# A change to a kernel

A Trainium2 kernel in raw Bass. Each change is traced through the code before it is run; then its result is given, and at the end why.

## The inputs

From the reference program:

~~~python
D_MODEL = 1024
BATCH = 1
SEQ = 256
DEPTH = 1
SC_WIDTH = D_MODEL // 4
SC_GROUPS = 4
SC_KERNEL = 3
SB_HEAD_DIM = 64
SB_HEADS = (D_MODEL // 4) // SB_HEAD_DIM
SB_WIDTH = SB_HEADS * SB_HEAD_DIM
SB_BLOCK = 128
SSM_INNER = D_MODEL // 2
SSM_HEAD_DIM = 64
SSM_HEADS = SSM_INNER // SSM_HEAD_DIM
SSM_GROUPS = 2
SSM_STATE = 64
SSM_CONV = 4
SSM_CHUNK = 256
SSM_CONV_DIM = SSM_INNER + 2 * SSM_GROUPS * SSM_STATE
N_BRANCH = 3
FFN_HIDDEN = -(-8 * D_MODEL // (3 * 256)) * 256
NORM_EPS = 1e-6
N_MOD = 6
PROJ_SIZES = (SC_WIDTH, SC_WIDTH, SC_WIDTH,
              SB_WIDTH, SB_WIDTH, SB_WIDTH,
              SSM_INNER, SSM_CONV_DIM, SSM_HEADS,
              D_MODEL, D_MODEL, D_MODEL)
IN_PROJ = sum(PROJ_SIZES)
MIX_WIDTH = D_MODEL
ATTN_WIDTH = MIX_WIDTH // 2
POOL_WIDTH = MIX_WIDTH - ATTN_WIDTH
N_HEADS = 8
HEAD_DIM = ATTN_WIDTH // N_HEADS
DILATED_BRANCHES = ((128, 1), (512, 4), (2048, 16))
MAX_SPAN = 2048
Q_BLOCK = 128
POOL_WINDOWS = (2, 4, 8, 16)
def setup_inputs(seed=0):
    out = dict(first_inputs(seed))
    for name, value in second_inputs(seed + 1).items():
        if name != "x":
            out[name + "_2"] = value
    return out
def setup_inputs(seed=0):
    import zlib
    import numpy as np
    out = dict(_drawn_inputs(seed))
    spreads = {}
    factors = {'ssm_conv_b': 8.0,
     'ssm_d': 6.394,
     'ssm_norm_w': 4.662,
     'b_ada_2': 5.412,
     'norm1_g_2': 5.341,
     'pool_scale_2': 3.599,
     'norm2_g_2': 3.697}
    for name, (base, spread) in spreads.items():
        noise = np.random.default_rng([zlib.crc32(name.encode()), seed]).standard_normal(out[name].shape)
        drawn = base * np.exp(spread * noise) if base else spread * noise
        out[name] = __import__('jax').numpy.asarray(drawn.astype(out[name].dtype))
    for name, factor in factors.items():
        out[name] = (out[name] * factor).astype(out[name].dtype)
    return out
~~~

## The kernel

This version passes the check below. Parts that the changes do not touch are left out, as marked.

~~~python
from contextlib import ExitStack
import numpy as np
import concourse.bass as bass
from concourse import mybir
ALU = mybir.AluOpType
ACT = mybir.ActivationFunctionType
F32 = mybir.dt.float32
F32R = mybir.dt.float32r
U32 = mybir.dt.uint32
X = mybir.AxisListType.X
P = 128
D = 1024
T = 256
NT = T // P
KC = D // P
UNIT = 2048
RING = 3
FB = 22
PAIRS = FB // 2
HEADS = 8
TOPK = 16
SLOTS = HEADS * TOPK
FEW = 4
GROUPS = NT * TOPK // FEW
EXPERTS_EACH = HEADS * NT * TOPK
EARLY_ROWS, LATE_ROWS = 10, 4
ROWS = EARLY_ROWS + LATE_ROWS
LATE_AT = 44
EPS = 1e-6
NEG = -1e30
ORDER = [("xbc", j) for j in range(3)] + [("sc", j) for j in range(3)] + [("qk", 0), ("qk", 1), ("v", 0)]
# ... lines 32 to 39 left out
AT = {name: n for n, name in enumerate(ORDER)}
UNITS = len(ORDER)
SPLIT0 = AT["gu", 0]
SPLITS = AT["wo2", 1] - SPLIT0
HALF = 3 * UNIT // 4
MODS = 48
MOD_EARLY = 8
MOD_FRONT = 28
MOD_READS = [8, 20, 48]
def DONE(kind, j):
    return AT[kind, j] + 1
def row_before(n):
    if n < LATE_AT:
        return n - EARLY_ROWS
    return n - ROWS if n >= LATE_AT + LATE_ROWS else -1
ROW_OF, USE_OF = [], []
# ... lines 56 to 61 left out
def gelus_through(n):
    last = EXPERTS_EACH - FEW
    return n // 2 + 1 if n < last else last // 2 + n - last + 1
SMALL = {}
_at = 0
for _name, _n in (("c", 8), ("c2", 8), ("mod_b", 96), ("g_pre_mix", 8), ("g_pre_ffn", 8), ("g_post_mix", 8),
                  ("g_post_ffn", 8), ("norm1", 8), ("norm2", 8), ("ssm_b", 6), ("ssm_w", 24), ("sc_w", 6),
                  ("ssm_norm", 4), ("pool_scale", 4), ("ssm_d", 4), ("dt_b", 8), ("a_log", 8), ("w_dt", 64),
                  ("ident", P), ("tri", P), ("ones", P), ("suffix", P),
                  ("pool_w", 512), ("keys", 256), ("sb_keep", 384), ("sb_bias", 384), ("ssm_bias", 384),
                  ("dist", 384), ("count", 384),
# ... lines 73 to 75 left out
SMALL_N = _at
def build(nc, stream, mod_w, small, x, band, final_g, experts, out):
    with ExitStack() as ctx:
        start = {}
        def sb(name, n, dt=F32):
            start[name] = nc.sbuf_base
            return ctx.enter_context(nc.sbuf_tensor(name, [P, n], dt))
        def sem(name):
            return ctx.enter_context(nc.semaphore(name))
        def rounded(name, host, at, *dims):
            t = nc.alloc_sbuf_tensor_at(name, [P, int(np.prod(dims))], F32R, offset=start[host] + 4 * at)
            return cut(t, 0, *dims)
        def cut(t, at, *dims):
            n = int(np.prod(dims))
            v = t[:, at:at + n]
            if len(dims) == 2:
                return v.rearrange("p (a b) -> p a b", a=dims[0])
            if len(dims) == 3:
                return v.rearrange("p (a b c) -> p a b c", a=dims[0], b=dims[1])
            return v
# ... lines 96 to 107 left out
        mT = mT_flat[:, :].rearrange("p (k t) -> p k t", k=KC)
        diag = sb("diag", D)
        gate_row = sb("gate_row", D)
        spare = sb("spare", UNIT)
# ... lines 112 to 117 left out
        ps = ctx.enter_context(nc.psum_tensor("ps", [P, 8, 512], F32))
        BM, BX = 2, 7
        B3 = 3
        def c_(name, a=0, b=None):
            lo, hi = SMALL[name]
            return sm[:, lo + a:(hi if b is None else lo + b)]
# ... lines 124 to 128 left out
        def mod_place(m):
            if 2 <= m < 5:
                return cut(gate_area, (m - 2) * UNIT, UNIT)
            if 5 <= m < MOD_EARLY:
                return cut(areaB, (m - 5) * UNIT, UNIT)
            return cut(mod_ring, (m % 2) * UNIT, UNIT)
        def early_bank(j):
            return (BM, BX, BM, BM)[j]
        def sum_place(m):
            if m < MOD_EARLY:
                return m % 4
            return m % 8 if m < MOD_FRONT else m % 2
        def mod_arrived(m):
            if m < MOD_EARLY:
                return mod_early_in[m], 16
            return mod_in[m % 2], 16 * ((m - MOD_EARLY) // 2 + 1)
# ... lines 145 to 182 left out
        spread_w = [cut(mod_sum, n * FEW * P, FEW, P) for n in range(2)]
        final_row = diag[:, :]
        sv = cut(mT_flat, 0, 4, TOPK)
        si = cut(mT_flat, 64, 4, TOPK).bitcast(U32)
# ... lines 187 to 200 left out
        unit_done = sem("unit_done")
        dve_step, act_step = sem("dve_step"), sem("act_step")
        c_silu = sem("c_silu")
        sq_sum, mean_sq, root = sem("sq_sum"), sem("mean_sq"), sem("root")
        xn_ready, x_T, col_ready, hT_act, hT_dve = (sem("xn_ready"), sem("x_T"), sem("col_ready"), sem("hT_act"),
                                                    sem("hT_dve"))
        evac = sem("evac")
        diag_ready, row_mm, row_ready = sem("diag_ready"), sem("row_mm"), sem("row_ready")
        dt_mm, dt_lin, dt_exp, dt_one, dt_log, a_exp, a_ready = (
            sem("dt_mm"), sem("dt_lin"), sem("dt_exp"), sem("dt_one"), sem("dt_log"), sem("a_exp"), sem("a_ready"))
        conv_done, xbc_ready = sem("conv_done"), sem("xbc_ready")
        sb_z, sb_log, sb_lk, sb_sum, sb_arg, sb_att, sb_out, sb_y = (
            sem("sb_z"), sem("sb_log"), sem("sb_lk"), sem("sb_sum"), sem("sb_arg"), sem("sb_att"), sem("sb_out"),
            sem("sb_y"))
        acs_mm, dec_arg, dec_exp, xs_T, x_tok_ready, bc_mm, w_ready, y_mm = (
            sem("acs_mm"), sem("dec_arg"), sem("dec_exp"), sem("xs_T"), sem("x_tok_ready"), sem("bc_mm"),
            sem("w_ready"), sem("y_mm"))
        ysq_ready, ysum_mm, yms, yroot, yc_ready, ya_ready = (
            sem("ysq_ready"), sem("ysum_mm"), sem("yms"), sem("yroot"), sem("yc_ready"), sem("ya_ready"))
        merged = sem("merged")
        res_done = sem("res_done")
        silu_done, hid_ready, hid_step = sem("silu_done"), sem("hid_ready"), sem("hid_step")
        hi_ready = sem("hi_ready")
        lo_dve, lo_pool = sem("lo_dve"), sem("lo_pool")
        hTh_act, hT_lo = sem("hTh_act"), sem("hT_lo")
        at_s, at_max, at_exp, at_p, at_T, at_pT, at_pv, at_o = (
            sem("at_s"), sem("at_max"), sem("at_exp"), sem("at_p"), sem("at_T"), sem("at_pT"), sem("at_pv"),
            sem("at_o"))
        at_read = sem("at_read")
        pool_mm, pool_ev, pool_out, pool_y = sem("pool_mm"), sem("pool_ev"), sem("pool_out"), sem("pool_y")
        s_mm, s_ready = sem("s_mm"), sem("s_ready")
        top_v, top_exp, idx_ready = sem("top_v"), sem("top_exp"), sem("idx_ready")
        row_in = [sem(f"row_in{r}") for r in range(ROWS)]
        rows_open, row_used, dot_done, gelu_done, spread_ready, weigh_step, y_done, pool_go = (
            sem("rows_open"), sem("row_used"), sem("dot_done"), sem("gelu_done"),
            sem("spread_ready"), sem("weigh_step"), sem("y_done"), sem("pool_go"))
        out_ready, out_done = sem("out_ready"), sem("out_done")
        mod_in = [sem("mod_in0"), sem("mod_in1")]
        mod_early_in = [sem(f"mod_early_in{n}") for n in range(MOD_EARLY)]
        mod_summed, mod_used, mod_read = sem("mod_summed"), sem("mod_used"), sem("mod_read")
        mod_step = sem("mod_step")
        route_step = sem("route_step")
        acs_col_mm, acs_read = sem("acs_col_mm"), sem("acs_read")
        class Steps:
            def __init__(self, eng, s):
                self.eng, self.s, self.n = eng, s, 0
            def __call__(self, ins):
                ins.then_inc(self.s, 1)
                self.n += 1
            def wait(self, back=0):
                self.eng.wait_ge(self.s, self.n - back)
        block = ctx.enter_context(nc.Block())
        @block.sync
        def _(sp):
            n_c, n_late = SMALL["c2"][1], SMALL["pool_w"][0]
            sp.dma_start(sm[:, 0:n_c], small[:, 0:n_c]).then_inc(c_in, 16)
            def load_pair(j):
                for m in (2 * j, 2 * j + 1):
                    sp.dma_start(mod_place(m), mod_w[m]).then_inc(mod_arrived(m)[0], 16)
            def first_load(s):
                sp.dma_start(slot[s], stream[s]).then_inc(w_in[s], 16)
            load_pair(0)
            sp.dma_start(x_sb, x).then_inc(x_in, 16)
            sp.dma_start(sm[:, n_c:n_late], small[:, n_c:n_late]).then_inc(small_in, 16)
            load_pair(1)
            load_pair(2)
            first_load(0)
            first_load(1)
            load_pair(3)
            first_load(2)
            sp.dma_start(sm[:, n_late:], small[:, n_late:]).then_inc(late_in, 16)
            def load(i, s, split):
                if split:
                    sp.wait_ge(lo_dve, RING * i + (s - RING + 1 - SPLIT0))
                    sp.wait_ge(lo_pool, RING * i + (s - RING + 1 - SPLIT0))
                else:
                    sp.wait_ge(unit_done, RING * i + (s - RING + 1))
                sp.dma_start(slot[s], stream[bass.ds(RING * i + s, 1)].rearrange("o p n -> p (o n)"))\
                    .then_inc(w_in[s], 16)
            edge, edge2 = (SPLIT0 + RING) // RING, (SPLIT0 + SPLITS + RING) // RING
            with sp.Fori(1, edge) as i:
                for s in range(RING):
                    load(i, s, False)
            for s in range(RING):
                load(edge, s, RING * edge + s >= SPLIT0 + RING)
            with sp.Fori(edge + 1, edge2) as i:
                for s in range(RING):
                    load(i, s, True)
            assert RING * edge2 == SPLIT0 + SPLITS + RING
            with sp.Fori(edge2, UNITS // RING) as i:
                for s in range(RING):
                    load(i, s, False)
            sp.wait_ge(out_ready, 1)
            sp.dma_start(out[0:P, :], xn[:, 0, :]).then_inc(out_done, 16)
            for b in range(2):
                sp.wait_ge(out_ready, 2 + b)
                sp.dma_start(out[P:2 * P, 512 * b:512 * b + 512], xn[:, 1, 512 * b:512 * b + 512]).then_inc(out_done, 16)
            sp.wait_ge(out_done, 48)
        @block.tensor
        def _(pe):
            mm = nc.tensor.matmul
            def arrived(kind, j):
                u = AT[kind, j]
                pe.wait_ge(w_in[u % RING], 16 * (u // RING + 1))
                return slot[u % RING]
            def mod_sum_over_partitions(m, columns=None):
                for b in range(2):
                    if m < MOD_EARLY and not columns:
                        at = 8 * (m % 2) + 2 * (m // 2) + b
                        o = ps[:, early_bank(m // 2), at:at + 1]
                    else:
                        o = columns[b] if columns else ps[:, BM, 2 * m + b:2 * m + b + 1]
                    at = T * sum_place(m) + b * P
                    last = mm(o, mod_sum[:, at:at + P], c_("ones", 0, 1),
                              start=True, stop=True)
                last.then_inc(mod_used, 1)
            def mod_units(*ms):
                for m in ms:
                    pe.wait_ge(mod_summed, m + 1)
                    if m in MOD_READS:
                        pe.wait_ge(mod_read, MOD_EARLY // 2 + MOD_READS.index(m))
                    elif m in (4, 6):
                        pe.wait_ge(mod_read, (1, 3)[m // 2 - 2])
                    mod_sum_over_partitions(m)
            def gemm_T(w, bank, rhs, new=None):
                for b in range(2):
                    for k in range(KC):
                        if new is not None and b == 0:
                            hT_chunk(new, k)
                        at = (b * KC + k) * P
                        last = mm(ps[:, bank, b * T:(b + 1) * T], w[:, at:at + P], rhs[:, k, :],
                                  start=(k == 0), stop=(k == KC - 1))
                return last
            def parts(kind, j):
                u = AT[kind, j]
                pe.wait_ge(lo_dve, u - SPLIT0 + 1)
                pe.wait_ge(lo_pool, u - SPLIT0 + 1)
                return w_hi[u % RING], w_lo[u % RING]
            def mm3(o, lhs, rhs, start, stop, **kw):
                mm(o, lhs[1], rhs[0], start=start, stop=False, **kw)
                mm(o, lhs[0], rhs[1], start=False, stop=False, **kw)
                return mm(o, lhs[0], rhs[0], start=False, stop=stop, **kw)
            hT_parts = (hT_h, hT_l)
            def gemm3_T(w, bank, new=None):
                for b in range(2):
                    for k in range(KC):
                        if new is not None and b == 0:
                            hT_chunk(new, k)
                        at = (b * KC + k) * P
                        last = mm3(ps[:, bank, b * T:(b + 1) * T], [v[:, at:at + P] for v in w],
                                   [v[:, k, :] for v in hT_parts], k == 0, k == KC - 1)
                return last
            evacs = [0]
            def bank_free():
                n = evacs[0]
                evacs[0] += 1
                if n >= 2:
                    pe.wait_ge(evac, n - 1)
                return n % 2
            def proj_T(kind, j):
                w = arrived(kind, j)
                gemm_T(w, bank_free(), hT).then_inc(unit_done, 1)
            def transposes(n):
                for t in range(NT):
                    pe.wait_ge(xn_ready, NT * n + t + 1)
                    for k in range(KC):
                        last = nc.tensor.transpose(ps[:, B3 + k // 2, (k % 2) * T + t * P:(k % 2) * T + (t + 1) * P],
                                                   xn[:, t, k * P:(k + 1) * P], c_("ident"))
                        if t == NT - 1 and k % 2:
                            last.then_inc(x_T, 1)
            def hT_chunk(n, k):
                m = 2 * (k // 4) + k % 2 + 1
                if n == 0:
                    pe.wait_ge(hT_act, k + 1)
                elif k // 2 % 2:
                    pe.wait_ge(hT_dve, 4 * (n - 1) + m)
                elif n in (1, 2):
                    pe.wait_ge(hT_lo, 4 * (n - 1) + m)
                else:
                    pe.wait_ge(hT_act, 4 * n + 4 + m)
            def broadcast_row(n):
                for h in range(2):
                    pe.wait_ge(diag_ready, n + 1)
                    if 2 * n + h > 0:
                        pe.wait_ge(row_ready, 2 * n + h)
                    mm(ps[:, BX, :], c_("ones"), diag[:, 512 * h:512 * h + 512], start=True, stop=True)\
                        .then_inc(row_mm, 1)
            def wide(kind, j, lhs, late_first=False):
                w = arrived(kind, j)
                bank = B3 + 2 * (j // 2)
                for t in range(NT):
                    for k in range(4):
                        kk = 4 * (j % 2) + k
                        last = mm(ps[:, bank + t, :], lhs[:, kk, t * P:(t + 1) * P], w[:, 512 * k:512 * k + 512],
                                  start=(kk == (4 if late_first else 0)), stop=(kk == (3 if late_first else KC - 1)),
                                  skip_group_check=late_first)
                last.then_inc(unit_done, 1)
            pe.wait_ge(small_in, 16)
            mod_units(0, 1)
            transposes(0)
            mod_units(2, 3)
            def xbc_part(j, *ks):
                w = arrived("xbc", j)
                for b in range(2):
                    for k in ks:
                        pe.wait_ge(hT_act, k + 1)
                        at = (b * KC + k) * P
                        last = mm(ps[:, (0, 1, BX)[j], b * T:(b + 1) * T], w[:, at:at + P], hT[:, k, :],
                                  start=(k == 0 and b == 0), stop=(k == KC - 1), skip_group_check=True)
                if KC - 1 in ks:
                    last.then_inc(unit_done, 1)
            xbc_part(0, 0, 1)
            xbc_part(0, 2, 3)
            mod_units(4, 5)
            xbc_part(0, 4, 5)
            xbc_part(1, 0, 1, 2, 3, 4, 5)
            pe.wait_ge(mod_read, 2)
            xbc_part(2, 0, 1)
            mod_units(6, 7)
            xbc_part(2, 2, 3, 4, 5)
            for j in range(3):
                xbc_part(j, 6, 7)
            evacs[0] = 3
            proj_T("sc", 0)
            pe.wait_ge(evac, 3)
            for t in range(NT):
                for k in range(KC):
                    last = mm(ps[:, BX, 8 * t:8 * t + 8], hT[:, k, t * P:(t + 1) * P],
                              c_("w_dt", 8 * k, 8 * k + 8), start=(k == 0), stop=(k == KC - 1))
            last.then_inc(dt_mm, 1)
            for j in range(1, 3):
                proj_T("sc", j)
            for j in range(2):
                proj_T("qk", j)
            w = arrived("v", 0)
            bank = bank_free()
            for t in range(NT):
                for k in range(KC):
                    last = mm(ps[:, bank, t * T:(t + 1) * T], hT[:, k, t * P:(t + 1) * P], w[:, k * T:(k + 1) * T],
                              start=(k == 0), stop=(k == KC - 1))
            last.then_inc(unit_done, 1)
            def sb_scores(h, part, stop):
                r = slice(64 * (h % 2), 64 * (h % 2) + 64)
                q, k = qk[r, h // 2, :], qk[r, 2 + h // 2, :]
                if part == 0:
                    return mm(ps[:, B3 + h, 0:T], k[:, 0:P], q[:, :], start=True, stop=stop)
                return mm(ps[:, B3 + h, T:T + P], k[:, P:T], q[:, P:T], start=True, stop=stop)
            pe.wait_ge(evac, 8)
            for h in range(4):
                sb_scores(h, 0, True)
                last = sb_scores(h, 1, True)
            last.then_inc(sb_z, 1)
            for j in range(2):
                proj_T("z", j)
            for j in range(12):
                proj_T("gl", j)
                if j == 3:
                    mod_units(*range(8, 12))
                if j == 2:
                    pe.wait_ge(sb_lk, 1)
                    for h in range(4):
                        sb_scores(h, 0, False)
                        mm(ps[:, B3 + h, P:T], c_("ones"), sbl[:, h, T:T + P], start=False, stop=False)
                        mm(ps[:, B3 + h, 0:T], c_("suffix"), sbl[:, h, 0:T], start=False, stop=True)
                        sb_scores(h, 1, False)
                        last = mm(ps[:, B3 + h, T:T + P], c_("suffix"), sbl[:, h, T:T + P], start=False, stop=True)
                    last.then_inc(sb_sum, 1)
                if j == 4:
                    for t in range(NT):
                        pe.wait_ge(xbc_ready, 6)
                        if t:
                            pe.wait_ge(x_tok_ready, t)
                        for b in range(4):
                            last = nc.tensor.transpose(ps[:, BX, b * P:(b + 1) * P], xbc[:, b, t * P:(t + 1) * P],
                                                       c_("ident"))
                        last.then_inc(xs_T, 1)
                if j == 5:
                    pe.wait_ge(a_ready, 1)
                    pe.wait_ge(x_tok_ready, NT)
                    acs = ps[:, BX, 0:16]
                    mm(acs[:, 0:8], c_("tri"), dtb[:, 16:24], start=True, stop=True)
                    mm(acs[:, 8:16], c_("ones"), dtb[:, 16:24], start=True, stop=False)
                    mm(acs[:, 8:16], c_("tri"), dtb[:, 24:32], start=False, stop=True).then_inc(acs_col_mm, 1)
                if j == 6:
                    pe.wait_ge(acs_read, 1)
                    pe.wait_ge(sb_att, 1)
                    pe.wait_ge(evac, 9)
                    for h in range(4):
                        r = slice(64 * (h % 2), 64 * (h % 2) + 64)
                        o = ps[r, BX, (h // 2) * T:(h // 2) * T + T]
                        mm(o, v1[:, 0, 64 * h:64 * h + 64], sba[:, h, 0:T], start=True, stop=True)
                        last = mm(o[:, P:T], v1[:, 1, 64 * h:64 * h + 64], sba[:, h, T:T + P], start=False, stop=True,
                                  skip_group_check=True)
                    last.then_inc(sb_out, 1)
                    pe.wait_ge(a_ready, 2)
                    lo = SMALL["tri"][0]
                    for h in range(8):
                        o = ps[:, B3 + h // 2, (h % 2) * T:(h % 2) * T + T]
                        mm(o, a_rep[:, h, :], sm[:, lo:lo + T], start=True, stop=True)
                        last = mm(o[:, P:T], a_rep[:, 8 + h, :], c_("tri"), start=False, stop=True,
                                  skip_group_check=True)
                    last.then_inc(acs_mm, 1)
                    mod_units(*range(12, 16))
                if j == 7:
                    pe.wait_ge(dec_arg, 16)
                    for g in range(2):
                        r = slice(64 * g, 64 * g + 64)
                        mm(ps[:, B3 + g, 0:T], xbc[r, 4, 0:P], xbc[r, 5, :], start=True, stop=True)
                        last = mm(ps[:, B3 + g, T:T + P], xbc[r, 4, P:T], xbc[r, 5, P:T], start=True, stop=True)
                    last.then_inc(bc_mm, 1)
                if j == 8:
                    pe.wait_ge(w_ready, 16)
                    for h in range(8):
                        r = slice(64 * (h % 2), 64 * (h % 2) + 64)
                        b = h // 2
                        o = ps[r, B3 + 2 + b // 2, (b % 2) * T:(b % 2) * T + T]
                        mm(o, x_tok[:, 0, 64 * h:64 * h + 64], decay[:, h, 0:T], start=True, stop=True)
                        last = mm(o[:, P:T], x_tok[:, 1, 64 * h:64 * h + 64], decay[:, h, T:T + P], start=False, stop=True,
                                  skip_group_check=True)
                    last.then_inc(y_mm, 1)
                if j == 9:
                    pe.wait_ge(ysq_ready, 1)
                    pe.wait_ge(sb_y, 1)
                    for g in range(2):
                        for b in range(2):
                            last = mm(ps[:, BX, g * T:(g + 1) * T], c_("ones"), ysq[:, 2 * g + b, :], start=(b == 0),
                                      stop=(b == 1))
                    last.then_inc(ysum_mm, 1)
            mod_units(*range(16, 20))
            pe.wait_ge(yms, 1)
            broadcast_row(0)
            pe.wait_ge(ya_ready, 1)
            pe.wait_ge(yc_ready, 1)
            for j in range(4):
                if j == 1:
                    pe.wait_ge(row_ready, 2)
                if j >= 2:
                    pe.wait_ge(merged, j - 1)
                w = arrived("br", j)
                banks = (3, 4, 5) if j % 2 == 0 else (6, 7, 0)
                at = 0
                for n, (y, kc) in enumerate(((ya, 2), (yb, 2), (yc, 4))):
                    for b in range(2):
                        for k in range(kc):
                            last = mm(ps[:, banks[n], b * T:(b + 1) * T], w[:, at:at + P], y[:, k, :],
                                      start=(k == 0), stop=(k == kc - 1))
                            at += P
                last.then_inc(unit_done, 1)
            pe.wait_ge(merged, 4)
            for j in range(4):
                wide("wo", j, mT)
            mod_units(*range(20, MOD_FRONT))
            transposes(1)
            def gate_up(j, bank):
                gemm3_T(parts("gu", j), bank, 1 if j == 0 else None).then_inc(unit_done, 1)
            def down(w, first, final):
                for f in range(2):
                    for t in range(NT):
                        for n in range(2):
                            cols_f = slice(f * D + 512 * n, f * D + 512 * n + 512)
                            last = mm3(ps[:, B3 + 2 * n + t, :],
                                       [v[:, f, t * P:(t + 1) * P] for v in (hid_h, hid_l)],
                                       [v[:, cols_f] for v in w], first and f == 0, final and f == 1,
                                       skip_group_check=True)
                last.then_inc(unit_done, 1)
            gate_up(0, 0)
            gate_up(1, 1)
            pe.wait_ge(hid_ready, 1)
            gate_up(2, 0)
            pe.wait_ge(hid_ready, 2)
            down(parts("dn", 0), True, False)
            gate_up(3, 1)
            with pe.Fori(2, PAIRS) as i:
                def parts_of(n):
                    u0 = AT["gu", 4] + n
                    pe.wait_ge(lo_dve, 3 * i + (u0 - SPLIT0 + 1 - 6))
                    pe.wait_ge(lo_pool, 3 * i + (u0 - SPLIT0 + 1 - 6))
                    return w_hi[u0 % RING], w_lo[u0 % RING]
                w = parts_of(0)
                pe.wait_ge(hid_ready, 2 * i - 1)
                gemm3_T(w, 0).then_inc(unit_done, 1)
                for n in range(2):
                    pe.wait_ge(mod_summed, 2 * i + (25 + n))
                    mod_sum_over_partitions(n, [ps[:, BM, bass.ds(4 * i + (48 + 2 * n + b), 1)] for b in range(2)])
                w = parts_of(1)
                pe.wait_ge(hid_ready, 2 * i)
                down(w, False, False)
                gemm3_T(parts_of(2), 1).then_inc(unit_done, 1)
            mod_units(46, 47)
            pe.wait_ge(hid_ready, FB)
            down(parts("dn", PAIRS - 1), False, True)
            pe.wait_ge(res_done, 2)
            broadcast_row(1)
            transposes(2)
            evacs[0] = 24
            for j in range(4):
                w = parts("qk2", j)
                if j >= 2:
                    pe.wait_ge(evac, 23 + j - 1)
                gemm3_T(w, j % 2, 2 if j == 0 else None).then_inc(unit_done, 1)
            def token_major(kind, bank):
                for j in range(2):
                    w = parts(kind, j)
                    for t in range(NT):
                        for k in range(4):
                            kk = 4 * j + k
                            last = mm3(ps[:, bank + t, :], [v[:, kk, t * P:(t + 1) * P] for v in hT_parts],
                                       [v[:, 512 * k:512 * k + 512] for v in w], kk == 0, kk == KC - 1)
                    last.then_inc(unit_done, 1)
            token_major("v2", B3)
            def att_scores(b):
                pe.wait_ge(evac, 29)
                if b:
                    pe.wait_ge(at_read, b)
                for n in range(4):
                    h = 4 * b + n
                    r = slice(64 * (h % 2), 64 * (h % 2) + 64)
                    q, k = qk2[r, h // 2, :], qk2[r, 4 + h // 2, :]
                    mm(ps[:, B3 + n, 0:P], q[:, 0:P], k[:, 0:P], start=True, stop=True)
                    last = mm(ps[:, B3 + n, P:384], q[:, P:T], k[:, :], start=True, stop=True)
                last.then_inc(at_s, 1)
            flat = ps[:, :, :].rearrange("p b n -> p (b n)")
            def att_transposes(b):
                pe.wait_ge(at_p, b + 1)
                if b == 0:
                    pe.wait_ge(evac, 31)
                    pe.wait_ge(mod_read, MOD_EARLY // 2 + 2)
                else:
                    pe.wait_ge(pool_y, 1)
                for n in range(4):
                    for m in range(3):
                        at = 384 * n + P * m
                        last = nc.tensor.transpose(flat[:, at:at + P], pnrm[:, n, P * m:P * m + P], c_("ident"))
                last.then_inc(at_T, 1)
            def att_values(b):
                pe.wait_ge(at_pT, b + 1)
                if b:
                    pe.wait_ge(at_o, b)
                else:
                    pe.wait_ge(row_ready, 6)
                for n in range(4):
                    h = 4 * b + n
                    r = slice(64 * (h % 2), 64 * (h % 2) + 64)
                    o = ps[r, BX, (n // 2) * T:(n // 2) * T + T]
                    mm(o, v2[:, 0, 64 * h:64 * h + 64], pT[:, n, 0:T], start=True, stop=True)
                    last = mm(o[:, P:T], v2[:, 1, 64 * h:64 * h + 64], pT[:, n, T:384], start=False, stop=True,
                              skip_group_check=True)
                last.then_inc(at_pv, 1)
            att_scores(0)
            pe.wait_ge(res_done, 4)
            broadcast_row(2)
            token_major("u2", 0)
            att_transposes(0)
            att_scores(1)
            att_values(0)
            pe.wait_ge(band_in, 16)
            for g in range(4):
                o = ps[:, g // 2, (g % 2) * T:(g % 2) * T + T]
                mm(o, u2[:, 0, g * P:(g + 1) * P], band_sb[:, 0, g, :], start=True, stop=True)
                last = mm(o[:, P:T], u2[:, 1, g * P:(g + 1) * P], band_sb[:, 1, g, P:T], start=False, stop=True,
                          skip_group_check=True)
            last.then_inc(pool_mm, 1)
            pe.wait_ge(pool_ev, 1)
            for g in range(4):
                last = mm(ps[:, g // 2, (g % 2) * T:(g % 2) * T + T], c_("pool_w", g * P, (g + 1) * P),
                          pooled[:, g, :], start=True, stop=True)
            last.then_inc(pool_out, 1)
            att_transposes(1)
            pe.wait_ge(pool_y, 1)
            pe.wait_ge(at_read, 2)
            wide("wo2", 1, mT, True)
            pe.wait_ge(at_o, 1)
            broadcast_row(3)
            wide("wo2", 3, mT, True)
            pe.wait_ge(row_ready, 8)
            att_values(1)
            pe.wait_ge(at_o, 2)
            wide("wo2", 0, mT, True)
            broadcast_row(4)
            wide("wo2", 2, mT, True)
            transposes(3)
            def sub_scores(h):
                pe.wait_ge(evac, 31 + h + 1)
                if h == 1:
                    pe.wait_ge(row_ready, 12)
                if h >= 2:
                    pe.wait_ge(s_ready, h - 1)
                for t in range(NT):
                    for p in range(2):
                        last = mm(ps[:, (BM, BX)[h % 2], (2 * t + p) * P:(2 * t + p + 1) * P],
                                  qh[:, h % 2, p * T + t * P:p * T + (t + 1) * P], c_("keys", p * P, (p + 1) * P),
                                  start=True, stop=True)
                last.then_inc(s_mm, 1)
            def head_scores(h):
                w = arrived("wq", h)
                if h >= 2:
                    pe.wait_ge(evac, 31 + h - 1)
                gemm_T(w, h % 2, hT, 3 if h == 0 else None).then_inc(unit_done, 1)
                if h == 0:
                    sub_scores(0)
                    broadcast_row(5)
                if h >= 2:
                    sub_scores(h - 1)
            def expert_sum(g):
                t = g % GROUPS // (GROUPS // NT)
                for n in range(FEW * g, FEW * g + FEW):
                    pe.wait_ge(spread_ready, n + 1)
                    first, final = n in (0, TOPK), n >= EXPERTS_EACH - 2 * TOPK and n % TOPK == TOPK - 1
                    for b in range(2):
                        last = mm(ps[:, B3 + 2 * t + b, :], spread_w[n // FEW % 2][:, n % FEW, :],
                                  row[ROW_OF[n]][:, D + 512 * b:D + 512 * b + 512], start=first, stop=final)
                        if n == EXPERTS_EACH - 1:
                            last.then_inc(y_done, 1)
                    if n < EXPERTS_EACH - 1:
                        last.then_inc(row_used, 1)
            for h in range(4):
                head_scores(h)
            for h in range(4, HEADS):
                expert_sum(2 * h - 8)
                expert_sum(2 * h - 7)
                head_scores(h)
            expert_sum(8)
            sub_scores(HEADS - 1)
            for g in range(9, HEADS * GROUPS):
                expert_sum(g)
        @block.scalar
        def _(act):
            step = Steps(act, act_step)
            A = nc.scalar.activation
            def squares(n, source, outs):
                for m, (s, o) in enumerate(zip(source, outs)):
                    A(o, s, ACT.Square, accum_out=stat[:, 8 * (n % 4) + m:8 * (n % 4) + m + 1]).then_inc(sq_sum, 1)
            def residual_squares(n, m):
                for t in range(NT):
                    act.wait_ge(res_done, NT * (n - 1) + t + 1)
                    A(xn[:, t, :], x_sb[:, t, :], ACT.Square, accum_out=stat[:, 8 * (m % 4) + t:8 * (m % 4) + t + 1])\
                        .then_inc(sq_sum, 1)
            def square_root(n, w):
                act.wait_ge(mean_sq, n + 1)
                A(stat[:, 32 + 2 * (n % 8):32 + 2 * (n % 8) + w], stat[:, 48 + 2 * (n % 8):48 + 2 * (n % 8) + w],
                  ACT.Sqrt).then_inc(root, 1)
            def hT_part(n):
                for k in range(KC) if n == 0 else (0, 1, 4, 5):
                    act.wait_ge(x_T, KC // 2 * n + k // 2 + 1)
                    src = ps[:, B3 + k // 2, (k % 2) * T:(k % 2) * T + T]
                    act.wait_ge(col_ready, 2 * (k // 2) + 2 if n == 0 else (8, 10, 11, 15)[n])
                    scale, bias = (cols[:, c + k:c + k + 1] for c in (16 * n, 16 * n + 8))
                    A(hT[:, k, :], src, ACT.Identity, scale=scale, bias=bias).then_inc(hT_act, 1)
                    if n in (1, 2):
                        A(hT_h[:, k, :], src, ACT.Identity, scale=scale, bias=bias).then_inc(hTh_act, 1)
            def copy_out(kind, j, dst, func=ACT.Identity, scale=1.0, bank=0, w=512):
                act.wait_ge(unit_done, DONE(kind, j))
                src = ps[:, bank, :].rearrange("p (b t) -> p b t", b=2)
                A(dst, src, func, scale=scale).then_inc(evac, 1)
            def split_hi(u, i=0):
                act.wait_ge(w_in[u % RING], i * 16 + 16 * (u // RING + 1))
                if u >= SPLIT0 + RING:
                    act.wait_ge(unit_done, i * RING + (u - RING + 1))
                A(w_hi[u % RING], slot[u % RING], ACT.Identity).then_inc(hi_ready, 1)
            def row_copy(n, halves):
                for h in range(2):
                    act.wait_ge(row_mm, 2 * n + h + 1)
                    A(halves[h], ps[:, BX, :], ACT.Identity).then_inc(row_ready, 1)
            gate_halves = [gate_row[:, 0:512], gate_row[:, 512:1024]]
            act.wait_ge(c_in, 16)
# ... lines 766 to 773 left out
            for j in range(3):
                copy_out("xbc", j, xbc_raw[:, 2 * j:2 * j + 2, 3:], bank=(0, 1, BX)[j])
                n += 1
            for j in range(3):
# ... lines 778 to 801 left out
            for j in range(12):
                copy_out("gl", j, gates[:, 2 * j:2 * j + 2, :], func=ACT.Sigmoid, bank=n % 2)
                n += 1
                if j == 4:
                    act.wait_ge(sb_arg, 1)
                    A(sba, sba, ACT.Exp).then_inc(sb_att, 1)
                    for t in range(NT):
                        act.wait_ge(xs_T, t + 1)
                        A(x_tok[:, t, :], ps[:, BX, :], ACT.Identity).then_inc(x_tok_ready, 1)
                if j == 6:
                    act.wait_ge(sb_out, 1)
                    A(yb, ps[:, BX, :].rearrange("p (b t) -> p b t", b=2), ACT.Identity).then_inc(sb_y, 1)
                if j == 6:
                    for hh in range(2):
# ... lines 816 to 818 left out
                if j == 9:
                    act.wait_ge(yms, 1)
                    A(ysq[:, 0:2, :], ysq[:, 0:2, :], ACT.Sqrt).then_inc(yroot, 1)
            row_copy(0, gate_halves)
# ... lines 823 to 860 left out
            def token_major(kind, dst, bank):
                act.wait_ge(unit_done, DONE(kind, 1))
                for t in range(NT):
                    A(dst[:, t, :], ps[:, bank + t, :], ACT.Identity).then_inc(evac, 1)
            token_major("v2", v2, B3)
            def att_exp(b):
                act.wait_ge(at_max, b + 1)
                for n in range(4):
                    for t, (lo, hi) in enumerate(((0, P), (P, 384))):
                        A(pnrm[:, n, lo:hi], pexp[:, n, lo:hi], ACT.Exp, scale=0.125,
                          bias=stat[:, 4 * t + n:4 * t + n + 1]).then_inc(at_exp, 1)
            def pT_copy(b):
                act.wait_ge(at_T, b + 1)
                if b:
                    act.wait_ge(at_pv, b)
                A(pT, flat_ps[:, 0:1536].rearrange("p (a b) -> p a b", a=4), ACT.Identity).then_inc(at_pT, 1)
            def o_copy(b):
                act.wait_ge(at_pv, b + 1)
                A(mT[:, 2 * b:2 * b + 2, :], ps[:, BX, :].rearrange("p (b t) -> p b t", b=2), ACT.Identity)\
                    .then_inc(at_o, 1)
            flat_ps = ps[:, :, :].rearrange("p b n -> p (b n)")
# ... lines 882 to 901 left out
            def score_copy(h):
                act.wait_ge(s_mm, h + 1)
                A(score[h], ps[:, (BM, BX)[h % 2], :], ACT.Identity).then_inc(s_ready, 1)
            def head_copy(h):
                act.wait_ge(unit_done, DONE("wq", h))
                if h >= 2:
                    act.wait_ge(s_mm, h - 1)
                A(qh[:, h % 2, :], ps[:, h % 2, :], ACT.Identity).then_inc(evac, 1)
                if h == 0:
                    score_copy(0)
                    row_copy(5, gate_halves)
                if h >= 2:
                    score_copy(h - 1)
            def gate_exp(n):
                act.wait_ge(top_v, n + 1)
                v = gate_h[0][:, n, :] if n < 2 else gate_h[(n - 1) % 2]
                A(v, v, ACT.Exp).then_inc(top_exp, 1)
            def gelu(g):
                size = 2 if g < HEADS * GROUPS - 1 else 1
                for r in range(0, FEW, size):
                    act.wait_ge(dot_done, FEW * g + r + size)
                    A(act_now[g % 4][:, r:r + size], now[g % 4][:, r:r + size], ACT.Gelu).then_inc(gelu_done, 1)
# ... lines 924 to 949 left out
        def _(pool):
            def load_mods(m0, m1):
                with pool.Fori(m0 // 2, m1 // 2) as i:
                    for n in range(2):
                        pool.wait_ge(mod_summed, 2 * i + (n - 1))
                        pool.sem_inc(pool_go, 1)
                        pool.dma_start(cut(mod_ring, n * UNIT, UNIT),
                                       mod_w[bass.ds(2 * i + n, 1)].rearrange("o p n -> p (o n)"))\
                            .then_inc(mod_in[n], 16)
            load_mods(MOD_EARLY, MOD_FRONT + 2)
            def load_mod(m, i=0):
                pool.wait_ge(mod_summed, i * 2 + (m - 1))
                pool.sem_inc(pool_go, 1)
                pool.dma_start(cut(mod_ring, (m % 2) * UNIT, UNIT),
                               mod_w[bass.ds(i * 2 + m, 1)].rearrange("o p n -> p (o n)")).then_inc(mod_in[m % 2], 16)
            def split_lo(u, i=0):
                s = u % RING
                pool.wait_ge(hi_ready, i * RING + (u - SPLIT0 + 1))
                nc.gpsimd.tensor_tensor(w_lo[s][:, HALF:], slot[s][:, HALF:], w_hi[s][:, HALF:].bitcast(F32),
                                        ALU.subtract).then_inc(lo_pool, 1)
            def hT_split(n):
                for m, k in enumerate((0, 1, 4, 5)):
                    pool.wait_ge(hTh_act, 4 * (n - 1) + m + 1)
                    nc.gpsimd.tensor_tensor(hT_l[:, k, :], hT[:, k, :], hT_h[:, k, :].bitcast(F32),
                                            ALU.subtract).then_inc(hT_lo, 1)
# ... lines 975 to 990 left out
            for u in range(AT["qk2", 2], SPLIT0 + SPLITS):
                split_lo(u)
            pool.wait_ge(row_mm, 12)
            pool.dma_start(final_row[:, :], final_g).then_inc(final_in, 16)
            pool.wait_ge(rows_open, 1)
# ... lines 996 to 1006 left out
        def _(dve):
            V = nc.vector
# ... lines 1009 to 1025 left out
            def normalise(n, r):
                for t in range(NT):
                    V.tensor_scalar(xn[:, t, :], x_sb[:, t, :], r[:, t:t + 1], None, ALU.mult).then_inc(xn_ready, 1)
# ... lines 1029 to 1056 left out
            def split_lo(u, i=0):
                s = u % RING
                dve.wait_ge(hi_ready, i * RING + (u - SPLIT0 + 1))
                V.tensor_tensor(w_lo[s][:, 0:HALF], slot[s][:, 0:HALF], w_hi[s][:, 0:HALF].bitcast(F32),
                                ALU.subtract).then_inc(lo_dve, 1)
            def mod_units(m0, m1, between=None):
                for m in range(m0, m1, 2):
                    if m == 0:
                        dve.wait_ge(c_silu, 1)
                    elif m >= 4:
                        dve.wait_ge(mod_used, m - 2 if m < MOD_EARLY else max(MOD_EARLY, m - 6))
                    for n in range(2):
                        dve.wait_ge(*mod_arrived(m + n))
                    vec = cols[:, 48 + 8 * (m // 24):56 + 8 * (m // 24)]
                    for at, ins in enumerate(mod_products([mod_place(m), mod_place(m + 1)], sum_place(m), vec,
                                                          step.wait)):
                        step(ins)
                        if at == 7 and between:
                            between()
# ... lines 1076 to 1086 left out
            def modulation(m0, m1):
                dve.wait_ge(mod_used, m1)
                V.tensor_tensor(modT[:, 2 * m0:2 * m1], ps[:, BM, 2 * m0:2 * m1], c_("mod_b", 2 * m0, 2 * m1),
                                ALU.add).then_inc(mod_read, 1)
                dve.wait_ge(mod_read, MOD_EARLY // 2 + MOD_READS.index(m1))
            ident8 = c_("ident").unsqueeze(1).to_broadcast([P, 8, P])
            diag3 = diag[:, :].rearrange("p (k n) -> p k n", k=8)
            def spread(n, vec):
                if n:
                    dve.wait_ge(row_mm, 2 * n)
                V.tensor_tensor(diag3, ident8, vec.unsqueeze(2).to_broadcast([P, 8, P]), ALU.mult)\
                    .then_inc(diag_ready, 1)
            def residual(n, r, rows):
                dve.wait_ge(row_ready, rows)
                for t in range(NT):
                    for b in (t, NT + t):
# ... lines 1103 to 1118 left out
            for k in range(4):
                for b in range(6):
                    w = c_("ssm_w", 4 * b + k, 4 * b + k + 1)
                    if k == 0:
                        if b % 2 == 0:
                            dve.wait_ge(evac, b // 2 + 1)
                        step(V.tensor_scalar(xbc[:, b, :], xbc_raw[:, b, 0:T], w, None, ALU.mult))
                    else:
# ... lines 1127 to 1138 left out
            step(V.tensor_tensor(lin.rearrange("p (t h) -> p t h", t=NT),
                                 ps[:, BX, 0:16].rearrange("p (t h) -> p t h", t=NT),
                                 c_("dt_b").unsqueeze(1).to_broadcast([P, NT, 8]), ALU.add))
            step.wait()
# ... lines 1143 to 1167 left out
            V.tensor_copy(a_rep, a.unsqueeze(2).to_broadcast([P, 16, P])).then_inc(a_ready, 1)
            dve.wait_ge(evac, 6)
            step(V.tensor_tensor(cx[:, :, 2:], sc[:, 2:4, :], sc[:, 4:6, :], ALU.mult))
            step.wait()
# ... lines 1172 to 1197 left out
            dve.wait_ge(acs_col_mm, 1)
            V.tensor_copy(dtb[:, 176:192], ps[:, BX, 0:16]).then_inc(acs_read, 1)
            mod_units(20, 22)
            dve.wait_ge(acs_mm, 1)
# ... lines 1202 to 1227 left out
            dve.wait_ge(ysum_mm, 1)
            V.tensor_scalar(ysq[:, 0:2, :], ps[:, BX, :].rearrange("p (b t) -> p b t", b=2), 1.0 / (2 * P), EPS, ALU.mult,
                            ALU.add).then_inc(yms, 1)
            dve.wait_ge(yroot, 1)
            step(V.reciprocal(ysq[:, 0:2, :], ysq[:, 0:2, :]))
# ... lines 1233 to 1248 left out
            for j in range(4):
                dve.wait_ge(unit_done, DONE("br", j))
                if j == 0:
                    dve.wait_ge(evac, 23)
                banks = (3, 4, 5) if j % 2 == 0 else (6, 7, 0)
                pr = prod[3 * (j % 2):3 * (j % 2) + 3]
# ... lines 1255 to 1268 left out
            def hidden(f, i=0):
                dve.wait_ge(silu_done, i * 2 + (f + 1))
                up = ps[:, f, T:2 * T]
                V.tensor_tensor(hid[:, f, :], sg[:, f, :], up, ALU.mult).then_inc(hid_step, 1)
                V.tensor_tensor(hid_h[:, f, :], sg[:, f, :], up, ALU.mult).then_inc(hid_step, 1)
                dve.wait_ge(hid_step, i * 4 + (2 * f + 2))
                V.tensor_tensor(hid_l[:, f, :], hid[:, f, :], hid_h[:, f, :].bitcast(F32), ALU.subtract)\
                    .then_inc(hid_ready, 1)
# ... lines 1277 to 1361 left out
            def own(ins):
                ins.then_inc(route_step, 1)
                n_step[0] += 1
            def settled():
                dve.wait_ge(route_step, n_step[0])
# ... lines 1367 to 1419 left out
            def gate_of(n):
                return gate_h[0][:, n:n + 1, :] if n < 2 else gate_h[(n - 1) % 2]
            def less_maximum(n):
                v = tv[:, n:n + 1, :] if n < 2 else tv
                V.tensor_tensor(gate_of(n), v, v[:, :, 0:1].to_broadcast([P, 1 if n < 2 else NT, TOPK]), ALU.subtract)\
                    .then_inc(top_v, 1)
            def normalise_gates(n):
                z = stat[:, 0:1 if n < 2 else NT]
                dve.wait_ge(top_exp, n + 1)
                V.tensor_reduce(z, gate_of(n), X, ALU.add).then_inc(weigh_step, 1)
                dve.wait_ge(weigh_step, n * 3 + 1)
                V.reciprocal(z, z).then_inc(weigh_step, 1)
                dve.wait_ge(weigh_step, n * 3 + 2)
                V.tensor_tensor(gate_of(n), gate_of(n), z.unsqueeze(2).to_broadcast([P, 1 if n < 2 else NT, TOPK]),
                                ALU.mult).then_inc(weigh_step, 1)
                dve.wait_ge(weigh_step, n * 3 + 3)
            def dot_product(n):
                t = n // TOPK % NT
                u = row[ROW_OF[n]][:, 0:D]
                dve.wait_ge(row_in[ROW_OF[n]], 16 * USE_OF[n])
                V.tensor_tensor_reduce(u, u, xn[:, t, :], 1.0, 0.0, ALU.mult, ALU.add,
                                       now[n // FEW % 4][:, n % FEW:n % FEW + 1]).then_inc(dot_done, 1)
            def spread_weight(n):
                t, h, r = n // TOPK % NT, n // (NT * TOPK), n % FEW
                dve.wait_ge(gelu_done, gelus_through(n))
                if n >= 2 * FEW:
                    dve.wait_ge(row_used, n - 2 * FEW + 1)
                V.tensor_scalar(spread_w[n // FEW % 2][:, r, :], c_("ident"), act_now[n // FEW % 4][:, r:r + 1],
                                gate_h[h % 2][:, t, n % TOPK:n % TOPK + 1], ALU.mult, ALU.mult)\
                    .then_inc(spread_ready, 1)
            def scale_shift(t):
                dve.wait_ge(row_ready, 10)
                dve.wait_ge(x_T, 4 * KC // 2)
                for rows, op in ((scale_row, ALU.mult), (shift_row, ALU.add)):
                    for b in range(2):
                        half = xn[:, t, 512 * b:512 * b + 512]
                        step(V.tensor_tensor(half, half, rows[b], op))
                    step.wait()
            def last_residual(t, b):
                half = slice(512 * b, 512 * b + 512)
                step(V.tensor_tensor(y_tmp[:, half], ps[:, B3 + 2 * t + b, :], gate_row[:, half], ALU.mult))
                step.wait()
                ins = V.tensor_tensor(x_sb[:, t, half], x_sb[:, t, half], y_tmp[:, half], ALU.add)
                if t == 1 or b == 1:
                    ins.then_inc(res_done, 1)
                else:
                    step(ins)
# ... lines 1467 to 1482 left out
            for g in range(1, HEADS * GROUPS - 1):
# ... lines 1484 to 1499 left out
                elif k == 5:
                    dve.wait_ge(row_ready, 12)
                    dve.wait_ge(row_used, EXPERTS_EACH - TOPK)
                    last_residual(0, 0)
# ... lines 1504 to 1534 left out
def _cols(v):
    return np.asarray(v).reshape(-1, P).T
def _t_units(w):
    w = w.reshape(KC, P, -1, 2, P).transpose(2, 1, 3, 0, 4)
    return w.reshape(w.shape[0], P, UNIT)
def _m_units(w):
    n = w.shape[1] // 512
    return w.reshape(2, 4, P, n, 512).transpose(3, 0, 2, 1, 4).reshape(2 * n, P, UNIT)
def _pair_blocks(w):
    k = w.shape[0] // P
    return w.reshape(k, P, KC // 2, 2, P).transpose(2, 1, 3, 0, 4).reshape(KC // 2, P, -1)
def _mod_units(w):
    return w.reshape(KC, P, -1, T).transpose(2, 1, 0, 3).reshape(-1, P, UNIT)
def _constants():
# ... lines 1549 to 1562 left out
    return {
        "ident": p == c, "tri": p <= c, "ones": np.ones((P, P)), "suffix": p >= c,
        "sb_keep": np.where(strict, -1.0, 0.0), "sb_bias": np.where(strict, 0.0, NEG),
        "ssm_bias": np.where(loose, 0.0, NEG), "dist": np.where(dist >= 0, dist, -NEG), "count": count,
        "iota": np.broadcast_to(np.arange(TOPK), (P, TOPK)),
    }, band.reshape(P, -1)
def kernel(**inputs):
# ... lines 1570 to 1625 left out
    args = [nc.dram_tensor(f"in_{n}", a.shape, mybir.dt.from_np(a.dtype), kind="ExternalInput").ap()
            for n, a in arrays.items()]
    out = nc.dram_tensor("out", (T, D), F32, kind="ExternalOutput").ap()
# ... lines 1629 to 1632 left out
~~~

## The check

Each version is built for the chip and then run in the instruction-level simulator with its race detector on. The run must end, and the outputs must be finite and agree with the reference within bounds. A version can fail by a data race, a semaphore race, a deadlock, NaN or inf, wrong values, a read of memory that it has not written, or a refusal by the build. The simulator fills memory that was never written with NaN and refuses most reads of bytes that still belong to an earlier tile. The race detector takes semaphore waits and drains, with what follows from them, as order. Queue order serves between TensorE's matmuls and transposes, except in the row-tile case below; on another engine it does not order a compute instruction's write after an earlier compute instruction's read, whatever the distance. It also counts as data races, when nothing orders them, two engines on one PSUM bank and 32-partition quadrant, reads included; two matmuls from different row tiles of one tiling mode into one bank and quadrant; and two Pool instructions in which different Q7 cores both read or both write the same 16 partitions, the cores being counted from each operand's start partition. A wait on an engine's compute instruction covers its earlier compute instructions. Most reads of SBUF or PSUM bytes last written under another tensor's name are refused, padding included.

## Change 1, to the kernel above

~~~diff
--- before.py
+++ after.py
@@ -378,13 +378,15 @@
                     pe.wait_ge(hT_lo, 4 * (n - 1) + m)
                 else:
                     pe.wait_ge(hT_act, 4 * n + 4 + m)
+            def broadcast_half(n, h):
+                pe.wait_ge(diag_ready, n + 1)
+                if 2 * n + h > 0:
+                    pe.wait_ge(row_ready, 2 * n + h)
+                mm(ps[:, BX, :], c_("ones"), diag[:, 512 * h:512 * h + 512], start=True, stop=True)\
+                    .then_inc(row_mm, 1)
             def broadcast_row(n):
                 for h in range(2):
-                    pe.wait_ge(diag_ready, n + 1)
-                    if 2 * n + h > 0:
-                        pe.wait_ge(row_ready, 2 * n + h)
-                    mm(ps[:, BX, :], c_("ones"), diag[:, 512 * h:512 * h + 512], start=True, stop=True)\
-                        .then_inc(row_mm, 1)
+                    broadcast_half(n, h)
             def wide(kind, j, lhs, late_first=False):
                 w = arrived(kind, j)
                 bank = B3 + 2 * (j // 2)
@@ -527,13 +529,11 @@
                                       stop=(b == 1))
                     last.then_inc(ysum_mm, 1)
             mod_units(*range(16, 20))
-            pe.wait_ge(yms, 1)
-            broadcast_row(0)
             pe.wait_ge(ya_ready, 1)
             pe.wait_ge(yc_ready, 1)
             for j in range(4):
                 if j == 1:
-                    pe.wait_ge(row_ready, 2)
+                    pe.wait_ge(yms, 1)
                 if j >= 2:
                     pe.wait_ge(merged, j - 1)
                 w = arrived("br", j)
@@ -549,6 +549,8 @@
             pe.wait_ge(merged, 4)
             for j in range(4):
                 wide("wo", j, mT)
+                if j < 2:
+                    broadcast_half(0, j)
             mod_units(*range(20, MOD_FRONT))
             transposes(1)
             def gate_up(j, bank):
~~~

### Trace

1. The hunks, in order.
 - Hunk 1: the body of `broadcast_row` is split out as `broadcast_half(n, h)`. It touches `diag_ready`, `row_ready`, `row_mm`, `diag` and bank BX = 7.
 - Hunk 2a: `pe.wait_ge(yms, 1)` and `broadcast_row(0)` are removed ahead of the "br" units.
 - Hunk 2b: at "br" j == 1, the wait on `row_ready` 2 becomes a wait on `yms` 1. The banks there are 6, 7 and 0.
 - Hunk 3: `broadcast_half(0, 0)` follows `wide("wo", 0, mT)` and `broadcast_half(0, 1)` follows `wide("wo", 1, mT)`. Both use bank 7.

2. Hunk 1. For n = 1 to 5 the loop `for h in range(2): broadcast_half(n, h)` emits the same wait on `diag_ready`, wait on `row_ready` 2n+h and matmul as before. The counts are unchanged, and operands and shapes are the same: fp32 SBUF inputs and 512 columns into one bank. The refactoring is neutral.

3. Hunk 3, bank 7 against the "wo" units. `wide` uses `bank = B3 + 2 * (j // 2)` plus t: banks 3 and 4 for j = 0, 1, and banks 5 and 6 for j = 2, 3. Bank 7 is not among them. Its last earlier users are "br" j = 1 and j = 3, with banks (6, 7, 0), read by the DVE merge. PE runs `pe.wait_ge(merged, 4)` before the "wo" loop, so those reads are done if `merged` follows them, as its use for reusing the same banks at j = 2, 3 requires. Part of the merge is left out. The first half waits for `diag_ready` 1, and the second for `row_ready` 1, which ACT raises after reading the first half. Bank 7 is ordered here.

4. Does ACT now block too long? After the "gl" loop ACT runs `row_copy(0, gate_halves)`, which waits for `row_mm` 1. That count now comes only after `merged` 4 and "wo" 0. Between "gl" and "wo", PE waits for `mod_summed` 17 to 20, `ya_ready`, `yc_ready`, `yms`, `merged` and `w_in`.
 - `yms` and `merged` come from DVE, and `w_in` from SP, whose loads follow `unit_done`.
 - DVE needs `yroot`, which ACT issues at j == 9, ahead of `row_copy(0)`. It also needs `evac` 23, the last "gl" copy, likewise ahead of it.
 - No printed wait in that stretch needs an ACT instruction behind `row_copy(0)`. DVE lines 1233 to 1248 and 1255 to 1268 are left out. No cycle appears in the printed lines.

5. `diag` and `gate_row`. `spread(1)` waits for `row_mm` 2 before rewriting `diag`, so the later read of `diag` is covered. `residual` starts with `dve.wait_ge(row_ready, rows)`, so a reader of the gate row still waits for the moved copies. The rest of `residual` is left out. This closes as far as printed.

6. Hunk 2b, bank 7 at "br" j == 1. Bank 7's earlier content is the `ysum_mm` result, written at PE j == 9. DVE reads it in the `V.tensor_scalar(...)` that carries `.then_inc(yms, 1)`. PE's `pe.wait_ge(yms, 1)` therefore orders that read before "br" 1's write. The earlier ACT reads of bank 7 (`sb_y`) were awaited at PE j == 9. Bank 7 closes.

7. Bank 6 at "br" j == 1. Heads 4 to 7 of `y_mm` land in bank `B3 + 2 + b // 2` = 6 for b = 2, 3, and bank 5 for b = 0, 1. Their consumption leads to `ysq_ready`, which PE awaited at j == 9, and to `yc_ready`, awaited before the loop. The exact DVE lines are left out; this part of the wait structure is untouched by the diff.

8. Bank 0 at "br" j == 1: who used it last, and who has read it? `bank_free()` hands out n % 2 with n counting evacuations.
 - `evacs[0] = 3` after the "xbc" units; sc takes n = 3, 4, 5; qk takes 6, 7; v takes 8; z takes 9, 10; and gl j takes 11 + j.
 - gl 10 has n = 21, bank 1. gl 11 has n = 22, bank 0, with a wait for `evac` 21 beforehand.
 - So bank 0 holds gl 11's product, and ACT reads it in `copy_out("gl", 11, ...)`, giving `evac` 23.
 The third "br" product of j == 1 (`yc`, n = 2, `banks[2]` = 0) overwrites bank 0, so it needs `evac` ≥ 23 or something that follows it.

9. How was this ordered before? The old wait for `row_ready` 2 is met by ACT's `row_copy(0, gate_halves)`, which stands after the whole "gl" loop on ACT. A wait on an ACT compute instruction covers its earlier compute instructions, so `row_ready` 2 carried gl 11's read. The removed wait did two jobs: bank 7's row copy and bank 0's evacuation.

10. Does the new wait, or any other before "br" 1, carry `evac` 23?
 - `yms` 1: its DVE instruction follows `ysum_mm`, issued by PE after gl 9. Nothing there depends on gl 11's copy.
 - `yc_ready`: DVE passes `dve.wait_ge(yroot, 1)`. ACT raises `yroot` at its j == 9, before its copies of gl 10 and gl 11, so it carries only `evac` 21 (3 + 3 + 2 + 1 + 2 + 10).
 - `mod_units(16..19)`: waits on `mod_summed` from DVE; no m in that range meets a `mod_read` wait.
 - `arrived("br", 1)`: the SP load follows `unit_done`, a PE count.
 - `merged`: waited only for j ≥ 2.
 - DVE's own `dve.wait_ge(evac, 23)` is after `dve.wait_ge(unit_done, DONE("br", 0))`. It reaches PE only through `merged` 1, that is at j == 2, one unit too late.

11. Could a left-out DVE wait before `yc_ready` or `ya_ready` supply it? Lines 1233 to 1248 are not printed. The explicit `evac` 23 wait stands later, at j == 0 of the merge, where the gates are first needed; it would be redundant had 23 been awaited earlier. Any ACT signal behind `row_copy(0)` cannot be awaited there, since ACT is now held until "wo". On the printed lines, no path exists.

12. What does the machine see? ACT reads `ps[:, 0, :]` for gl 11 while PE may write bank 0, all 128 partitions. The Trainium skill's PSUM page says that TensorE writing and ScalarE accessing one bank and quadrant at once is a collision that hardware does not arbitrate, and that semaphores must guard by bank and quadrant. In practice ACT may finish gl 11 during DVE's reciprocal work and "br" 0, but that is timing, which the detector does not take as order.

13. Weighing. The `row_copy` delay, `diag` and bank 7 close on the printed waits. Bank 0 stays open: gl 11's ACT read against the third product of "br" j == 1, the ordering of which left with `row_ready` 2. The forecast is a data race in PSUM bank 0; the remaining doubt is an unseen DVE wait on `evac` 23 ahead of `yc_ready`.

Verdict before the run: it fails with a data race (chance of passing: 9 in 100).

### Result

The version failed with a data race.

~~~text
PsumBankConflict: PSUM bank conflict (core 0): PE WRITE(ps) and the earlier Activation READ(ps) both use PSUM bank 0, partitions 0-31, and nothing orders them: the earlier instruction is Activation instruction #54 and engine PE is only synchronized with Activation instructions through #52.
Prior Instruction I-3065 : ACT Activation wait:S[unit_done]>=23 out=[dt.float32@gate_area_set+5632:[[6144, 128], [1, 512]]] in=[dt.float32@ps_set:[[4096, 128], [1, 512]], 0, 1, 0] func=ActivationFunctionType.Sigmoid  update:S[evac]++1
Current Instruction I-900 :  PE Matmult out=[dt.float32@ps_set:[[4096, 128], [1, 256]]] in=[dt.float32@areaB_set:[[9728, 128], [1, 256]], dt.float32@ring_set+1024:[[6144, 128], [1, 128]]] start_tensor_calc=True stop_tensor_calc=False tile_size=(128, 128) tile_position=(0, 0) 
~~~

## Trying a fix

Step 10 found it. `unit_done` 23 marks Activation #54 as the gl 11 copy; #52 fits `yroot`. The PE write's 256 columns and weight offset 1024 fit the first `yc` matmul of "br" 1. PE needs `evac` 23 at j == 1.

~~~diff
--- before.py
+++ after.py
@@ -535,4 +535,5 @@
                 if j == 1:
                     pe.wait_ge(yms, 1)
+                    pe.wait_ge(evac, 23)
                 if j >= 2:
                     pe.wait_ge(merged, j - 1)
~~~

`evac` 23 is raised by the gl 11 copy itself, so its read of bank 0 precedes all of "br" 1. That copy stands ahead of `row_copy(0)` on ACT and needs only `unit_done` 23, so no cycle arises. Increment 24 follows a later PE unit and cannot race. Bank 7 keeps `yms`, and the moved halves stay where they are. The remaining risk is a left-out line that relied on the early row copy. Chance of passing: 91 in 100.

The patched version passed the check.

The run confirms that `evac` 23 orders gl 11's read before "br" 1; the patched version was not run on a chip. It cures the fault and keeps the moved broadcasts. The products in banks 6 and 7 now wait too, though bank 0 alone needs it. "needs only `unit_done` 23" is false: ACT's queue first passes `act.wait_ge(yms, 1)`, still without a cycle. What was said of increment 24 rests partly on left-out copies.

## Why change 1 failed

Before the change, ACT's place in its own queue protected bank 0: `row_copy(0, gate_halves)` stands behind the whole "gl" loop, so a wait on its result covered the last "gl" read.

The deciding rule, that two engines on one bank and quadrant must be ordered, is in the message and in the Trainium skill's PSUM page. The hardware does not arbitrate, so a chip is exposed to wrong data; whether the two overlap there was not run.

The trace in hindsight. The forecast was right. Steps 8 to 10 decided it and hold. Step 11 rested on left-out DVE lines; the result settles that none of them orders gl 11's copy before "br" 1. Steps 3, 4, 5 and 7 also rested partly on left-out lines. The patched version keeps the moved half-row broadcasts and passes, so bank 7, `diag` and the ACT delay raise no failure there.

To carry over. When a wait is replaced because the work it names has moved, list what else it covered, such as earlier reads by the same engine of other PSUM banks. Then check that the next matmuls' writes to each bank and quadrant are still ordered after the last access there by another engine, by a wait on that access, on a later compute instruction or drain of that engine, or on something that follows from such a wait.
